# A change to a kernel

A Trainium2 kernel in raw Bass. Each change is traced through the code before it is run; then its result is given, and at the end why.

## The inputs

From the reference program:

~~~python
D_MODEL = 1024
BATCH = 1
SEQ = 256
DEPTH = 2
SSD_HEADS = 16
SSD_HEAD_DIM = 64
SSD_WIDTH = SSD_HEADS * SSD_HEAD_DIM
SSD_GROUPS = 4
SSD_STATE = 128
CONV_K = 4
SSD_CHUNK = 128
CONV_DIM = SSD_WIDTH + 2 * SSD_GROUPS * SSD_STATE
ATT_HEADS = 16
ATT_HEAD_DIM = 64
ATT_WIDTH = ATT_HEADS * ATT_HEAD_DIM
ATT_BRANCHES = ((128, 1), (512, 4), (2048, 16))
BAND_BLOCK = 128
MIX_WIDTH = SSD_WIDTH + ATT_WIDTH
IN_PROJ = SSD_WIDTH + CONV_DIM + SSD_HEADS + 3 * ATT_WIDTH
D_FF = 2816
EPS = 1e-6
DEPTH_2 = 1
CONV_DIM_2 = 512
CONV_WIDTH = 31
GLA_HEADS = 4
GLA_DK = 128
GLA_DV = 256
GLA_LOWRANK = 16
GLA_TAU = 16.0
GLA_CHUNK = 64
QK_DIM = GLA_HEADS * GLA_DK
V_DIM = GLA_HEADS * GLA_DV
N_BRANCH = 2
N_GROUPS = 4
EXPERTS_PER_GROUP = 8
N_EXPERTS = N_GROUPS * EXPERTS_PER_GROUP
TOP_K = 2
D_EXPERT = 512
N_MOD = 6
IN_SIZES = (2 * CONV_DIM_2, QK_DIM, QK_DIM, V_DIM, V_DIM, GLA_LOWRANK, N_BRANCH * D_MODEL)
_drawn_inputs = setup_inputs
def setup_inputs(seed=0):
    out = dict(first_inputs(seed))
    for name, value in second_inputs(seed + 1).items():
        if name != "x":
            out[name + "_2"] = value
    return out
def setup_inputs(seed=0):
    import zlib
    import numpy as np
    out = dict(_drawn_inputs(seed))
    spreads = {}
    factors = {'ffn1_norm': 3.5,
     'd_skip': 5.963,
     'ssd_norm': 3.205,
     'q_norm': 8.0,
     'k_norm': 8.0,
     'ffn2_norm': 5.293,
     'b_ada_2': 4.612,
     'g_norm1_2': 6.376,
     'b_dw_2': 64.0,
     'g_conv_ln_2': 64.0,
     'b_conv_ln_2': 200.0,
     'b_conv_pw_2': 157.92,
     'w_a2_2': 3.524,
     'b_a2_2': 34.582,
     'g_gla_norm_2': 8.0,
     'g_norm2_2': 5.044,
     'b_router_g_2': 22.965,
     'b_router_e_2': 80.078}
    for name, (base, spread) in spreads.items():
        noise = np.random.default_rng([zlib.crc32(name.encode()), seed]).standard_normal(out[name].shape)
        drawn = base * np.exp(spread * noise) if base else spread * noise
        out[name] = __import__('jax').numpy.asarray(drawn.astype(out[name].dtype))
    for name, factor in factors.items():
        out[name] = (out[name] * factor).astype(out[name].dtype)
    return out
~~~

## The kernel

This version passes the check below. Parts that the changes do not touch are left out, as marked.

~~~python
import itertools
from contextlib import ExitStack
import concourse.bass as bass
from concourse import mybir
import numpy as np
F32 = mybir.dt.float32
F32R = mybir.dt.float32r
U32 = mybir.dt.uint32
ALU = mybir.AluOpType
ACT = mybir.ActivationFunctionType
AX_X = mybir.AxisListType.X
P = 128
SEQ = 256
NT = SEQ // P
D = 1024
KD = D // P
DEPTH = 2
D_FF = 2816
NF = D_FF // P
# ... lines 20 to 32 left out
SLOTS = 4
SLOT = KD * BLK
SLOT_D = D
LOAD = 16
# ... lines 37 to 45 left out
CONV_W = 31
GH = 4
DK = 128
DV = 256
RANK = 16
# ... lines 51 to 53 left out
N_GROUPS = 4
PER_GROUP = 8
EXPERTS = N_GROUPS * PER_GROUP
# ... lines 57 to 60 left out
PIECES = 8
SH1, SC1, GA1, SH2, SC2, GA2, SHF, SCF = range(PIECES)
# ... lines 63 to 107 left out
def two_blocks(nc, d, out):
    fills = []
    slots, rows_d = [], []
    for l in range(DEPTH):
# ... lines 112 to 116 left out
        for j in range(8):
            fills += [(("qk", l, j), 1), (("bc", l, j), 1)]
        fills += [(("v", l, 0), 1), (("v", l, 1), 1), (("state", l), 2), (("v", l, 2), 1), (("off", l), 2),
                  (("v", l, 3), 1), (("qkt", l), 8), (("yt", l), 4), (("att", l), 2 * HEADS + 4),
                  (("mod", 4 * l + 1), 1), (("ffn", 2 * l + 1), NF)]
        slots += [(("ffn", 2 * l), NF), (("win", l), 24), (("wout", l), 8), (("ffn", 2 * l + 1), NF)]
# ... lines 123 to 129 stand in the diff
    fills += [(("r", 0), 1), ("cross", 1), (("r", 1), 1), ("o", GH), (("r", 2), 1), (("r", 3), 1), ("osum", 2)]
    fills += [(("gates", j), 1) for j in range(4)] + [("mean", 1), (("gates", 4), 1), ("var", 1)]
    fills += [(("gates", j), 1) for j in range(5, 8)]
    fills += [(("pwa", 0), 1), (("pwb", 0), 1), (("pwa", 1), 1), (("pwb", 1), 1), ("ygla", 4), (("norm", U1 + 1), 4), ("router", 2),
              ("count", 1), ("moe", 7 + EXPERTS // 2 * 16)]
    slots += [("win2", N_PROJ2), ("pw", 2), ("glao", 4), ("wout2", 4), ("moe", EXPERTS * CPE)]
    rows_d += [("moe", EXPERTS * CPE)]
    BLOCKS = ("xbc", "z", "qk", "v", "qk2", "v2", "pc", "r", "gates", "ygla", "pwb")
    FILL, RING, ROWD = Order(fills), Order(slots), Order(rows_d)
    AF = attention_fills()
    ctx = ExitStack()
    with ctx:
        def sb(name, shape, dt=F32):
            return ctx.enter_context(nc.sbuf_tensor(name, shape, dt))
        def sem(name):
            return ctx.enter_context(nc.semaphore(name))
        with nc.sbuf_tensor("ring", [P, SLOTS, SLOT], F32) as ring, \
                nc.sbuf_tensor("ring_d", [P, SLOTS, SLOT_D], F32) as ring_d, \
                nc.sbuf_tensor("arena", [P, ARENA], F32) as arena:
# ... lines 149 to 152 left out
        with nc.sbuf_tensor("pad_z", [P, rings + A_Z], F32), nc.sbuf_tensor("in_z", [P, SLOT], F32R) as in_z:
            pass
        with nc.sbuf_tensor("pad_v2", [P, rings + A_V2], F32), nc.sbuf_tensor("in_v2", [P, KD, SEQ], F32R) as in_v2, \
                nc.sbuf_tensor("in_pc", [P, KD, SEQ], F32R) as in_pc, \
                nc.sbuf_tensor("in_rT", [P, KD, SEQ], F32R) as in_rT, \
                nc.sbuf_tensor("pad_osq", [P, A_OSQ - A_RT - KD * SEQ + SHIFT_U2], F32), \
                nc.sbuf_tensor("u2l", [P, KD, SEQ], F32R) as u2l:
            pass
        ring_low = sb("ring_low", [P, SLOTS, SLOT], F32R)
        ring_d_low = sb("ring_d_low", [P, SLOTS, SLOT_D], F32R)
# ... lines 163 to 179 left out
        A_OUT = low_at[0]
# ... lines 181 to 194 left out
        xnT = sb("xnT", [P, KD, SEQ])
# ... lines 196 to 205 left out
        wa2 = sb("wa2", [RANK, GH * DK])
        wr = sb("wr", [P, KD, N_GROUPS + EXPERTS])
        br = sb("br", [P, N_GROUPS + EXPERTS])
        mod = sb("mod", [P, PIECES, KD])
# ... lines 210 to 237 left out
        after = at[0]
# ... lines 239 to 245 left out
        after = at[0]
# ... lines 247 to 285 left out
        a1T = part([SEQ])
# ... lines 287 to 289 left out
        lev_e = part([2, GH * SEQ])
# ... lines 291 to 294 left out
        attn = part([2 * GH, P])
# ... lines 296 to 300 left out
        zpad = part([NC2, SEQ + CONV_W - 1])
# ... lines 302 to 305 left out
        rg = graw
        rgs = bcum
# ... lines 308 to 318 stand in the diff
        garow = graw.rearrange("p a b -> p (a b)")
        shrow = lev_qk[:, 1, :]
        rows_d2 = nc.dram_tensor("rows_scratch", [PIECES * KD + 3 * KD, P], F32, kind="Internal").ap()
# ... lines 322 to 356 left out
        rows = arena[:, A_OUT:A_OUT + 4 * P].rearrange("p (a b) -> p a b", a=4)
# ... lines 358 to 370 left out
        loaded = [sem(f"loaded{s}") for s in range(SLOTS)]
# ... lines 372 to 374 left out
        filled = sem("filled")
        drained = [sem(f"drained{b}") for b in range(4)]
        acc_free = sem("acc_free")
        acc_half = sem("acc_half")
        x_ready = sem("x_ready")
# ... lines 380 to 434 left out
        merged_ready = sem("merged_ready")
# ... lines 436 to 441 stand in the diff
        rows_out = sem("rows_out")
# ... lines 443 to 476 left out
        def wait_filled(eng, m):
            eng.wait_ge(filled, fill_count(m))
        def wait_slot_read(eng, n0, i=0, j=0):
            n = n0 + j
            eng.wait_ge(freed[n % SLOTS], i + (n // SLOTS + 1))
        def wait_drained(eng, m0, i=0, j=0):
            m = m0 + j
            eng.wait_ge(drained[m % 4], i + (m // 4 + 1))
        PAIRS = KD // 2
        X_PAIRS = PAIRS * (U1 - 1)
# ... lines 487 to 489 left out
        def bank_of(m):
            return misc[:, m % 4, :]
        def wait_summed(eng, n0, i, j):
            n = n0 + j
            eng.wait_ge(freed_d[n % SLOTS], i + (n // SLOTS + 1))
        def block_part(n):
            return ring[:, n % SLOTS, :].rearrange("p (k f) -> p k f", k=KD)
        KH = KD // 2
# ... lines 498 to 504 left out
        def wait_split(eng, sems, n0, i=0, j=0):
            eng.wait_ge(sems[(n0 + j) % SLOTS], i + split_count(n0 + j))
        def wait_split_d(eng, sems, n0, i=0, j=0):
# ... lines 508 to 573 left out
        def _(sp):
# ... lines 575 to 599 left out
            def ffn(f):
# ... lines 601 to 672 left out
        def _(pe):
# ... lines 674 to 677 left out
            def claim_bank(m0, i=0, j=0):
                m = m0 + j
                if m >= 4 or not isinstance(i, int):
                    pe.wait_ge(drained[m % 4], i + m // 4)
                return bank_of(m)
# ... lines 683 to 685 left out
            def turn(m0, src, groups):
                for q in groups:
# ... lines 688 to 693 left out
                    mm.then_inc(filled, 1)
# ... lines 695 to 699 left out
            def rows_again():
                m0 = FILL["rows"]
                for q in range(4):
# ... lines 703 to 706 left out
                    mm.then_inc(filled, 1)
            def idle_products(count):
                for _ in range(count):
                    pe.matmul(acc[:, 0, 0:P], ones[:, :], ones[:, :], start=True, stop=True, skip_group_check=True)
# ... lines 711 to 737 left out
                return mm
# ... lines 739 to 746 stand in the diff
                cs = slice(0, P)
                if u:
# ... lines 749 to 752 left out
                    first_block(u, parts, b).then_inc(filled, 1)
# ... lines 754 to 772 left out
                mm.then_inc(filled, 1)
            def gate_up(m0, n0, u, i, c, row_within=False):
# ... lines 775 to 788 left out
                mm.then_inc(filled, 1)
            def down_turned(m0, n0, d0, f, i, c, start, stop, between=()):
# ... lines 791 to 796 left out
                for k in range(KD):
                    ks = slice(k * P, (k + 1) * P)
# ... lines 799 to 830 left out
            def ffn(f, a, u, pieces=()):
# ... lines 832 to 1096 left out
            def modulation(p):
                pe.wait_ge(ada_ready, p + 1)
                b = claim_bank(FILL["mod", p])
                for k in range(KD):
                    mm = pe.matmul(b[:, k:k + 1], adas[p % 2][:, k * P:(k + 1) * P], ones[:, 0:1], start=True, stop=True)
                mm.then_inc(filled, 1)
            def w_in2():
# ... lines 1104 to 1122 stand in the diff
                    else:
                        toks_split(FILL["v2", k - 4], 4 + k)
# ... lines 1125 to 1138 left out
            def pairs(k):
                if k == len(LEVELS):
                    for j in range(4):
                        wait_drained(pe, FILL["qk2", j])
                else:
                    pe.wait_ge(lev_qk_ready, k + 1)
                for t in range(NT):
# ... lines 1146 to 1154 left out
                    mm.then_inc(filled, 1)
            def cross():
# ... lines 1157 to 1162 left out
                mm.then_inc(filled, 1)
            def attended():
# ... lines 1165 to 1170 left out
                for h in range(GH):
# ... lines 1172 to 1179 left out
                    mm.then_inc(filled, 1)
            def squares():
                for h in range(GH):
                    wait_drained(pe, FILL["o"] + h)
                for q in range(2):
# ... lines 1185 to 1189 left out
                    mm.then_inc(filled, 1)
            def moment(k, name, src):
# ... lines 1192 to 1195 left out
                mm.then_inc(filled, 1)
            def conv_branch():
                pe.wait_ge(zs_ready, 1)
                for j in range(2):
# ... lines 1200 to 1202 left out
                    for q in range(2):
# ... lines 1204 to 1208 left out
                                               start=(k == 0), stop=(k == NC2 - 1))
                        mm.then_inc(freed[n % SLOTS] if q else filled, 1)
# ... lines 1211 to 1227 stand in the diff
                    pe.wait_ge(w2_low, W2_SPLIT.index(30 + r) + 1)
                    pe.wait_ge(merged_ready, r + 1)
                def part_of(r, kk, c):
                    k = 2 * r + kk
                    cs = slice(c * 512, (c + 1) * 512)
                    wh = w2_high_home(W2_SPLIT.index(30 + r)).rearrange("p k f -> p (k f)")\
# ... lines 1234 to 1265 left out
            def turns_and_router():
# ... lines 1267 to 1271 left out
                def logits(half):
                    for k in range(half * KD // 2, (half + 1) * KD // 2):
                        if k % 2 == 0:
                            wait_drained(pe, FILL["norm", U1 + 1] + k // 2)
# ... lines 1276 to 1435 left out
            def params():
                pe.wait_ge(params_in, N_PARAMS * 16)
                for i, n in enumerate((N_COLA, N_COLA, P, N_COLC)):
                    b = claim_bank(FILL["params"] + i)
                    pe.transpose(b[:, 0:n], rows[0:n, i, :], ident[0:n, 0:n]).then_inc(filled, 1)
# ... lines 1441 to 1445 left out
            for l in range(DEPTH):
                if not l:
                    turn_rows(0)
                    idle_products(10)
                ffn(2 * l, 4 * l, 3 * l, (4,) if l else ())
                if not l:
                    modulation(0)
                ssd_and_projections(l, 4 * l + 1)
# ... lines 1454 to 1463 stand in the diff
            turns_and_router()
# ... lines 1465 to 1473 left out
        def _(pool):
# ... lines 1475 to 1479 left out
            def rows_for_steps(l):
# ... lines 1481 to 1483 left out
                for k in range(KD):
                    pool.wait_ge(x_ready, PAIRS * 3 * l + k // 2 + 1)
                    ins = pool.tensor_scalar(xn[:, k, :], xT[:, k, :], cola[:, l, C_MIX + k:C_MIX + k + 1], None, ALU.mult)
                ins.then_inc(xn_ready, 1)
            for j in range(SLOTS):
                pool.wait_ge(loaded[j], LOAD)
            for j in range(2):
                pool.wait_ge(loaded_d[j], LOAD)
# ... lines 1492 to 1496 left out
            for l in range(DEPTH):
                for col, src in ((C_FFN1, line(d["ffn1_norm"][l])), (C_MIX, line(d["mix_norm"][l])),
# ... lines 1499 to 1502 left out
                    pool.dma_start(rows[col:col + k, l, :], src).then_inc(params_in, 16)
                for col, name in ((C_QN, "q_norm"), (C_KN, "k_norm")):
                    src = d[name][l:l + 1, :].unsqueeze(1).to_broadcast([1, 2, HD])
                    pool.dma_start(rows[col:col + 1, l, :].rearrange("a (b c) -> a b c", b=2), src).then_inc(params_in, 16)
            for col, src in ((B_ADA, d["b_ada_2"][0]), (B_ADA + 48, d["b_ada_f_2"]), (B_C, d["c_2"][0]),
# ... lines 1508 to 1511 left out
                pool.dma_start(rows[col:col + src.shape[0], 2, :], src).then_inc(params_in, 16)
# ... lines 1513 to 1524 left out
            for p in range(PIECES):
# ... lines 1526 to 1528 left out
                for k in range(KD):
# ... lines 1530 to 1532 left out
                    if k == 0:
                        if p >= 2:
                            pool.wait_ge(filled, fill_count(FILL["mod", p - 2]))
                        if p and p % 2 == 0:
                            pool.wait_ge(hid_low, NF * (p // 2) + 4)
# ... lines 1538 to 1548 left out
            pool.dma_start(rows_d2[0:PIECES * KD, :], modt[0:PIECES * KD, 0:P]).then_inc(rows_out, 16)
            pool.dma_start(rows_d2[PIECES * KD:, :], modt[0:3 * KD, P:2 * P]).then_inc(rows_out, 16)
# ... lines 1551 to 1562 left out
        def _(act):
# ... lines 1564 to 1572 left out
            act.wait_ge(first_turned, 1)
# ... lines 1574 to 1579 stand in the diff
                act.activation(xsc[:, 1, :], x[:, 1, :], ACT.Square, accum_out=ss[:, 1:2]).then_inc(act_step, 1)
                n[0] += 1
                act.wait_ge(act_step, n[0])
                act.wait_ge(var_ready, 1)
# ... lines 1584 to 1589 stand in the diff
                xh = rows_at[u][0]
                if u:
                    for k in range(KD):
                        act.wait_ge(x_ready, PAIRS * (u - 1) + k // 2 + 1)
# ... lines 1594 to 1596 left out
                for q in range(4):
                    wait_filled(act, FILL["norm", u] + q)
# ... lines 1599 to 1613 left out
            def rms(u, after_it):
# ... lines 1615 to 1618 left out
                act.activation(row_rstd[:, :], acc[:, 0, 0:SEQ], ACT.Copy).then_inc(row_ready, 1)
            def high_block(n0, i, j):
                s = (n0 + j) % SLOTS
                act.wait_ge(loaded[s], i * LOAD + LOAD * ((n0 + j) // SLOTS + 1))
                act.activation(high_b[:, s, :], ring[:, s, :], ACT.Copy).then_inc(high_in[s], 1)
            def high_rows(d0, i, c):
                s = (d0 + c) % SLOTS
                act.wait_ge(loaded_d[s], i * LOAD + LOAD * ((d0 + c) // SLOTS + 1))
                act.activation(high_r[:, s, :], ring_d[:, s, :], ACT.Copy).then_inc(high_in_d[s], 1)
# ... lines 1628 to 1642 left out
            def ffn(f, u):
# ... lines 1644 to 1814 left out
            def out_high_piece(l, k):
                r = k // 2
                n = RING["wout", l] + r
                if k % 2 == 0:
                    act.wait_ge(loaded[n % SLOTS], LOAD * (n // SLOTS + 1))
# ... lines 1820 to 1823 left out
                act.activation(out_high(k), rows_part(n)[:, k % 2, :], ACT.Copy).then_inc(out_high_in, 1)
            def attention(l):
                m0 = FILL["att", l]
                scale = HD ** -0.5
                def values_turned(q):
                    m = m0 + AF["Y", q]
                    wait_filled(act, m)
                    act.activation(xl[:, 2 * q:2 * q + 2, :], bank_of(m).rearrange("p (a b) -> p a b", a=2),
                                   ACT.Copy).then_inc(y_high, 1)
                for h in range(HEADS + 2):
# ... lines 1834 to 1840 left out
                    if h >= 2:
                        hh = h - 2
                        m = m0 + AF["T", hh]
                        wait_filled(act, m)
                        if hh >= 2:
                            act.wait_ge(av_done, HEADS * l + hh - 1)
                        act.activation(pT[:, hh % 2, :], bank_of(m)[:, 0:3 * P], ACT.Copy).then_inc(pt_ready, 1)
# ... lines 1848 to 1852 left out
            def evac(m, n, dst, src_n, func=ACT.Copy, scale=1.0):
                wait_slot_read(act, n)
                act.activation(dst, bank_of(m).rearrange("p (a b) -> p a b", a=2), func, scale=scale)\
                    .then_inc(drained[m % 4], 1)
# ... lines 1857 to 1913 stand in the diff
                    wait_filled(act, m)
# ... lines 1915 to 1931 stand in the diff
                    if j == 6:
# ... lines 1933 to 1937 left out
                        ins.then_inc(zs_ready, 1)
# ... lines 1939 to 1946 stand in the diff
                    s = n % SLOTS
                    wait_pair(act, half, i, x)
                    act.activation(high_b[:, s, :], ring[:, s, :], ACT.Copy).then_inc(high_in[s], 1)
                def high_d(i, half, c):
                    s = (ROWD["moe"] + c) % SLOTS
                    wait_pair_d(act, half, i, c)
                    act.activation(high_r[:, s, :], ring_d[:, s, :], ACT.Copy).then_inc(high_in_d[s], 1)
                def copy3(i, j, dst, src):
                    act.activation(dst, src, ACT.Copy).then_inc(drained[(M0 + j) % 4], 1)
# ... lines 1956 to 1973 left out
                def tokens(i, groups, turn_=0):
                    for q in groups:
                        wait_pair_filled(act, i, F_TOKENS[q] if turn_ == 0 else q - 3)
                        act.activation(ue[:, 2 * q:2 * q + 2, :, 0:CAP],
                                       bank_of(M0 + TOKENS[q])[:, 0:2 * P].rearrange("p (a b c) -> p a b c", a=2, b=2),
                                       ACT.Copy).then_inc(ue_high, 1)
# ... lines 1980 to 2038 left out
            for l in range(DEPTH):
# ... lines 2040 to 2045 left out
                if not l:
                    for i, dst in enumerate((cola[:, 0, :], cola[:, 1, :], colb[:, :], colc[:, :])):
                        m = FILL["params"] + i
                        wait_filled(act, m)
                        act.activation(dst, bank_of(m)[:, 0:dst.shape[1]], ACT.Copy).then_inc(drained[m % 4], 1)
# ... lines 2051 to 2063 left out
                for g in range(2):
                    high_block(RING["ffn", 2 * l + 1], 0, g)
# ... lines 2066 to 2085 stand in the diff
            turned(FILL["norm", U1 + 1], range(4), xnT, 0, lambda k: gains[:, 1, k:k + 1])
            act.wait_ge(var_ready, 2)
# ... lines 2088 to 2090 left out
            for x_ in range(4):
                b = RING["moe"] + x_
                act.wait_ge(loaded[b % SLOTS], LOAD * (b // SLOTS + 1))
                act.activation(high_b[:, b % SLOTS, :], ring[:, b % SLOTS, :], ACT.Copy).then_inc(high_in[b % SLOTS], 1)
# ... lines 2095 to 2115 left out
        def _(dve):
# ... lines 2117 to 2123 left out
            def link(ins):
                after_step(step(ins))
# ... lines 2126 to 2144 left out
            def norm(u, gain, shift=None):
                dve.tensor_tensor_reduce(xsc[:, 0, :], x[:, 0, :], x[:, 0, :], 1.0, 0.0, ALU.mult, ALU.add,
                                         ss[:, 0:1]).then_inc(var_ready, 1)
                modulation(4 * DEPTH - 1)
# ... lines 2149 to 2154 stand in the diff
                xh, xl = rows_at[u]
                if u:
                    for k in range(KD):
                        dve.wait_ge(xh_ready, tiles_before(u) + k + 1)
                        dve.scalar_tensor_tensor(out=xl[:, k, :], in0=xT[:, k, :], scalar=gain(k),
                                                 in1=xh[:, k, :].bitcast(F32), op0=ALU.mult, op1=ALU.subtract)\
# ... lines 2161 to 2213 left out
            def ffn(f, u, pieces=()):
# ... lines 2215 to 2223 left out
                def chunk(i, j, more_, first_=False):
# ... lines 2225 to 2227 left out
                    dve.wait_ge(filled, i * 4 + fill_count(m0 + j))
# ... lines 2229 to 2244 left out
                with dve.Fori(0, (NF - 2) // 4 - 1) as i:
                    for j in range(2, 6):
# ... lines 2247 to 2252 stand in the diff
                    return add_turned(u + 1, 0.5, lambda: wait_summed(dve, d0, 0, NF - 1), pieces[1:])
                for q in range(4):
                    wait_drained(dve, FILL["rows"] + q)
                add_x(u + 1, lambda t: half_rstd[:, t:t + 1], lambda: wait_summed(dve, d0, 0, NF - 1), pieces[1:])
            def add_turned(u, factor, wait_last, between=()):
                for q in range(PAIRS):
# ... lines 2259 to 2265 left out
                    ks = slice(2 * q, 2 * q + 2)
                    dve.scalar_tensor_tensor(out=xT[:, ks, :], in0=accT[:, ks, :], scalar=factor, in1=xT[:, ks, :],
                                             op0=ALU.mult, op1=ALU.add).then_inc(x_ready, 1)
                dve.wait_ge(x_ready, PAIRS * u)
                dve.nop().then_inc(acc_free, 1)
            def add_x(u, factor, wait_last, between=()):
                for c in range(2):
# ... lines 2273 to 2283 left out
                    dve.nop().then_inc(x_ready, 1)
# ... lines 2285 to 2287 left out
            def ssd_and_projections(l):
                n0 = RING["win", l]
                sums(3 * l + 1)
                def low_w_block(b):
                    n = n0 + 8 + b
                    wait_split(dve, high_in, n)
                    dve.tensor_tensor(ring_low[:, n % SLOTS, :], ring[:, n % SLOTS, :],
                                      high_w(b).bitcast(F32), ALU.subtract).then_inc(low_in[n % SLOTS], 1)
# ... lines 2296 to 2529 left out
            def low_of(b):
                n = RING["win2"] + W2_SPLIT[b]
                dve.wait_ge(w2_high, b + 1)
                dve.tensor_tensor(ring_low[:, n % SLOTS, :], ring[:, n % SLOTS, :],
# ... lines 2534 to 2546 stand in the diff
                    wait_filled(dve, m)
                    for hh in range(2):
                        h = 2 * q + hh
                        ins = dve.tensor_scalar(graw[:, h, :], bank_of(m)[:, hh * SEQ:(hh + 1) * SEQ],
                                                colb[:, B_A2 + h:B_A2 + h + 1], None, ALU.add)
                    ins.then_inc(drained[m % 4], 1)
                for q in range(2):
                    wait_drained(dve, FILL["a2"] + q)
# ... lines 2555 to 2597 left out
            def branches():
# ... lines 2599 to 2609 stand in the diff
                    for k, c in itertools.islice(taps, n):
                        if k == 0:
                            last[c] = step(dve.tensor_scalar(zc[:, c, :], zpad[:, c, 0:SEQ], colc[:, c:c + 1],
# ... lines 2613 to 2620 left out
                for k in range(len(LEVELS) + 1):
# ... lines 2622 to 2624 left out
                    if k == 4:
# ... lines 2626 to 2629 left out
                        dve.nop().then_inc(pc_read, 1)
                    if k >= 4:
                        convolve(8)
                    for t in range(NT):
                        m = FILL["pairs", k] + t
                        wait_filled(dve, m)
                        dve.copy_predicated(attn[:, t * GH:(t + 1) * GH, :],
                                            masks[:, k:k + 1, :].bitcast(U32).to_broadcast([P, GH, P]),
                                            bank_of(m).rearrange("p (a b) -> p a b", a=GH))\
                            .then_inc(drained[m % 4], 1)
# ... lines 2640 to 2660 stand in the diff
                    dve.tensor_scalar(rg[:, 2 * q:2 * q + 2, :], bank_of(m).rearrange("p (a b) -> p a b", a=2),
                                      1.0 / DV, EPS, ALU.mult, ALU.add).then_inc(drained[m % 4], 1)
                for q in range(2):
# ... lines 2664 to 2696 stand in the diff
                o4 = oT.rearrange("p (h c) s -> p h c s", h=GH)
# ... lines 2698 to 2700 left out
                for k in range(KD):
                    ins = dve.scalar_tensor_tensor(out=oT[:, k, :], in0=oT[:, k, :],
                                                   scalar=colb[:, B_GLA + k:B_GLA + k + 1], in1=rT[:, k, :],
# ... lines 2704 to 2713 stand in the diff
                for q in range(4):
# ... lines 2715 to 2719 left out
                    for c in range(2):
                        k = 2 * q + c
                        ins = dve.scalar_tensor_tensor(out=merged[:, k, :], in0=bank_of(m)[:, c * SEQ:(c + 1) * SEQ],
# ... lines 2723 to 2729 stand in the diff
                    wait_slot_read(dve, RING["glao"] + q)
                    wait_drained(dve, FILL["pwa", 0] + q)
                    dve.tensor_tensor(osq[:, ks, :], bank_of(m).rearrange("p (a b) -> p a b", a=2),
                                      gT[:, KD + 2 * q:KD + 2 * q + 2, :], ALU.mult).then_inc(drained[m % 4], 1)
                    wait_drained(dve, m)
                    link(dve.tensor_tensor(merged[:, ks, :], merged[:, ks, :], osq[:, ks, :], ALU.add))
# ... lines 2736 to 2743 stand in the diff
                s = step(dve.memset(comb.rearrange("p a b -> p (a b)"), 0.0))
# ... lines 2745 to 2747 left out
                for c in range(2):
# ... lines 2749 to 2759 left out
                    dve.nop().then_inc(x_ready, 1)
# ... lines 2761 to 2766 left out
            def routing():
                n36 = N_GROUPS + EXPERTS
                for t in range(NT):
                    m = FILL["router"] + t
                    wait_filled(dve, m)
                    dve.scalar_tensor_tensor(out=logit[:, t, :], in0=bank_of(m)[:, 0:n36], scalar=rstd[:, t:t + 1],
                                             in1=br[:, :], op0=ALU.mult, op1=ALU.add).then_inc(drained[m % 4], 1)
# ... lines 2774 to 2976 left out
            def final():
                for t in range(NT):
                    dve.wait_ge(std_ready, U1 + 3 + t)
# ... lines 2980 to 2991 left out
            for l in range(DEPTH):
# ... lines 2993 to 3015 left out
                for g in range(2):
                    low_block(RING["ffn", 2 * l + 1], 0, g)
                add_turned(3 * l + 2, 1.0, lambda: wait_slot_read(dve, RING["wout", l] + 7))
# ... lines 3019 to 3029 stand in the diff
            inverse_rms(U1 + 1)
# ... lines 3031 to 3071 left out
~~~

## The check

Each version is built for the chip and then run in the instruction-level simulator with its race detector on. The run must end, and the outputs must be finite and agree with the reference within bounds. A version can fail by a data race, a semaphore race, a deadlock, NaN or inf, wrong values, a read of memory that it has not written, or a refusal by the build. The simulator fills memory that was never written with NaN and refuses most reads of bytes that still belong to an earlier tile.

## Change 1, to the kernel above

~~~diff
--- before.py
+++ after.py
@@ -123,7 +123,7 @@
         rows_d += [(("ffn", 2 * l), NF), (("ffn", 2 * l + 1), NF)]
     U1 = 3 * DEPTH
     A1 = 4 * DEPTH
-    fills += [("rows", 4), (("mod", 6), 1), (("mod", 7), 1), (("norm", U1), 4), ("modt", 1), ("shift", 1), ("a1", 1), (("qk2", 0), 1), ("a2", 2)]
+    fills += [("rows", 4), (("mod", 6), 1), (("mod", 7), 1), ("shift", 1), ("modt", 1), (("norm", U1), 4), ("a1", 1), ("a2", 2), (("qk2", 0), 1)]
     fills += [(("qk2", j), 1) for j in range(1, 4)]
     for k in range(len(LEVELS) + 1):
         fills += [(("pc" if k < 4 else "v2", k % 4), 1), (("pairs", k), 2)]
@@ -308,11 +308,11 @@
         modt = arena[:, 0:2 * P]
         u2h = u2_rows[:, SHIFT_U2:SHIFT_U2 + KD * SEQ].rearrange("p (a b) -> p a b", a=KD)
         osq = q2k2
-        W2_SPLIT = (1, 2, 3, 4, 5, 6, 7, 8, 9, 10, 11, 14, 15, 16, 17, 18, 19, 20, 21, 22, 23) + tuple(range(26, 34))
+        W2_SPLIT = tuple(range(24)) + tuple(range(26, 34))
         merged_h, merged_l = in_rT, in_v2
         def w2_high_home(b):
-            if b % 3 < 2:
-                a = ring_d_low[:, 2 * (b % 3):2 * (b % 3) + 2, :].rearrange("p a b -> p (a b)")
+            if b % 3 != 1:
+                a = ring_d_low[:, b % 3:b % 3 + 2, :].rearrange("p a b -> p (a b)")
             else:
                 a = (in_rT if W2_SPLIT[b] < 12 else in_pc).rearrange("p a b -> p (a b)")
             return a.rearrange("p (k f) -> p k f", k=KD)
@@ -436,6 +436,7 @@
         gains_ready = sem("gains_ready")
         modt_ready = sem("modt_ready")
         u2_high = sem("u2_high")
+        u2_low = sem("u2_low")
         w2_high = sem("w2_high")
         w2_low = sem("w2_low")
         pc_read = sem("pc_read")
@@ -739,8 +740,6 @@
             def norm(u):
                 pe.wait_ge(xsc_ready, 2)
                 turn(FILL["norm", u], xsc, range(4))
-                for q in range(4):
-                    wait_drained(pe, FILL["norm", u] + q)
             def first_gate_up(m0, n0, u):
                 xh, xl = rows_at[u]
                 b = claim_bank(m0)
@@ -1104,19 +1103,21 @@
                 n0 = RING["win2"]
                 b = claim_bank(FILL["a1"])
                 for k in range(KD):
+                    if k % 2 == 0:
+                        wait_drained(pe, FILL["norm", U1] + k // 2)
                     mm = pe.matmul(b[0:RANK, 0:SEQ], wa1[:, k, :], xnT[:, k, :], start=(k == 0), stop=(k == KD - 1))
                 mm.then_inc(filled, 1)
+                wait_drained(pe, FILL["a1"])
+                for q in range(2):
+                    b = claim_bank(FILL["a2"] + q)
+                    for hh in range(2):
+                        h = 2 * q + hh
+                        mm = pe.matmul(b[:, hh * SEQ:(hh + 1) * SEQ], wa2[:, h * DK:(h + 1) * DK], a1T[0:RANK, :],
+                                       start=True, stop=True)
+                    mm.then_inc(filled, 1)
+                pe.wait_ge(u2_low, 2)
                 for j in range(4):
                     cols_split(FILL["qk2", j], j)
-                    if j == 0:
-                        wait_drained(pe, FILL["a1"])
-                        for q in range(2):
-                            b = claim_bank(FILL["a2"] + q)
-                            for hh in range(2):
-                                h = 2 * q + hh
-                                mm = pe.matmul(b[:, hh * SEQ:(hh + 1) * SEQ], wa2[:, h * DK:(h + 1) * DK],
-                                               a1T[0:RANK, :], start=True, stop=True)
-                            mm.then_inc(filled, 1)
                 for k in range(len(LEVELS) + 1):
                     if k < 4:
                         cols_split(FILL["pc", k], 4 + k)
@@ -1211,17 +1212,19 @@
                 pe.wait_ge(og_ready, 1)
                 for j in range(4):
                     cols_split(FILL["ygla"] + j, 26 + j)
+            def shift_logits():
+                wait_drained(pe, FILL["mod", SH2])
+                b = claim_bank(FILL["shift"])
+                for k in range(KD):
+                    mm = pe.matmul(b[:, 0:N_GROUPS + EXPERTS], mod[:, SH2, k:k + 1].to_broadcast([P, P]),
+                                   wr[:, k, :], start=(k == 0), stop=(k == KD - 1))
+                mm.then_inc(filled, 1)
             def turned_columns():
                 pe.wait_ge(gains_ready, 1)
                 b = claim_bank(FILL["modt"])
                 pe.transpose(b[0:PIECES * KD, 0:P], mod[:, :, :].rearrange("p a b -> p (a b)"), ident)
                 pe.transpose(b[0:3 * KD, P:2 * P], gains[:, :, :].rearrange("p a b -> p (a b)"), ident)\
                     .then_inc(filled, 1)
-                b = claim_bank(FILL["shift"])
-                for k in range(KD):
-                    mm = pe.matmul(b[:, 0:N_GROUPS + EXPERTS], mod[:, SH2, k:k + 1].to_broadcast([P, P]),
-                                   wr[:, k, :], start=(k == 0), stop=(k == KD - 1))
-                mm.then_inc(filled, 1)
             def w_out2():
                 pe.wait_ge(acc_free, A1)
                 def parts_in(r):
@@ -1454,10 +1457,10 @@
                 attention_and_out(l, 4 * l + 2)
                 ffn(2 * l + 1, 4 * l + 3, 3 * l + 2, (6,) if l else (2, 3))
             modulation(4 * DEPTH - 1)
-            pe.wait_ge(x_ready, X_PAIRS + 1)
-            idle_products(16)
+            shift_logits()
+            turned_columns()
+            idle_products(4)
             norm(U1)
-            turned_columns()
             w_in2()
             conv_branch()
             w_out2()
@@ -1574,6 +1577,12 @@
             act.activation(first[:, :, :].rearrange("p a b -> p (a b)"), acc[:, 1, 512:512 + 2 * KD], ACT.Copy)\
                 .then_inc(first_ready, 1)
             act.wait_ge(first_ready, 1)
+            def columns_out():
+                m = FILL["modt"]
+                wait_filled(act, m)
+                act.activation(modt[0:PIECES * KD, 0:P], bank_of(m)[0:PIECES * KD, 0:P], ACT.Copy)
+                act.activation(modt[0:3 * KD, P:2 * P], bank_of(m)[0:3 * KD, P:2 * P], ACT.Copy)\
+                    .then_inc(drained[m % 4], 1)
             def norm(u, gain, dst=xnT, shift=None):
                 root_table(u)
                 act.wait_ge(x_ready, X_PAIRS + 2)
@@ -1584,6 +1593,7 @@
                 act.activation(std, ss, ACT.Sqrt, scale=1.0 / D, bias=eps).then_inc(std_ready, 1)
                 act.wait_ge(rstd_ready, u + 1)
                 act.activation(xsc[:, 1, :], x[:, 1, :], ACT.Copy, scale=rstd[:, 1:2]).then_inc(xsc_ready, 1)
+                columns_out()
                 if gain:
                     turned(FILL["norm", u], (0, 2), dst, 0, gain, shift)
             def rows_high(u, gain):
@@ -1857,57 +1867,62 @@
             def decay_exp(s):
                 act.wait_ge(lev_ready, s + 1)
                 act.activation(lev_e[:, s % 2, :], lev_e[:, s % 2, :], ACT.Exp, scale=1.0 / TAU).then_inc(lev_exp, 1)
+            def high_w2(b):
+                n0 = RING["win2"]
+                n = n0 + W2_SPLIT[b]
+                act.wait_ge(loaded[n % SLOTS], LOAD * (n // SLOTS + 1))
+                if b >= 3:
+                    wait_slot_read(act, n0 + W2_SPLIT[b - 3])
+                elif b < 2:
+                    wait_summed(act, ROWD["ffn", 2 * DEPTH - 1], 0, NF - 3)
+                if b == 13:
+                    act.wait_ge(pc_read, 1)
+                act.activation(w2_high_home(b).rearrange("p k f -> p (k f)"), ring[:, n % SLOTS, :], ACT.Copy)\
+                    .then_inc(w2_high, 1)
             def w_in2():
-                m, n0 = FILL["a1"], RING["win2"]
-                wait_filled(act, m)
-                act.activation(a1T[0:RANK, :], bank_of(m)[0:RANK, 0:SEQ], ACT.Copy).then_inc(drained[m % 4], 1)
+                n0 = RING["win2"]
                 def qk2_out(j):
                     evac(FILL["qk2", j], n0 + j, q2k2[:, 2 * j:2 * j + 2, :], 2, scale=DK ** -0.5 if j < 2 else 1.0)
                 def v2_out(j):
                     evac(FILL["v2", j], n0 + 8 + j, v2[:, :, j * BLK:(j + 1) * BLK], 2)
                 def r_out(j):
                     evac(FILL["r", j], n0 + 12 + j, rT[:, 2 * j:2 * j + 2, :], 2, ACT.Silu)
-                def high(b):
-                    n = n0 + W2_SPLIT[b]
-                    act.wait_ge(loaded[n % SLOTS], LOAD * (n // SLOTS + 1))
-                    if b >= 3:
-                        wait_slot_read(act, n0 + W2_SPLIT[b - 3])
-                    if b == 11:
-                        act.wait_ge(pc_read, 1)
-                    act.activation(w2_high_home(b).rearrange("p k f -> p (k f)"), ring[:, n % SLOTS, :], ACT.Copy)\
-                        .then_inc(w2_high, 1)
-                for q in (1, 3):
-                    wait_drained(act, FILL["norm", U1] + q)
-                act.activation(u2h, xnT[:, :, :], ACT.Copy).then_inc(u2_high, 1)
-                high(0)
-                high(1)
-                qk2_out(0)
-                high(2)
+                wait_filled(act, FILL["norm", U1] + 3)
+                for c in range(2):
+                    for q in range(2 * c, 2 * c + 2):
+                        wait_drained(act, FILL["norm", U1] + q)
+                    ks = slice(c * KH, (c + 1) * KH)
+                    act.activation(u2h[:, ks, :], xnT[:, ks, :], ACT.Copy).then_inc(u2_high, 1)
+                m = FILL["a1"]
+                wait_filled(act, m)
+                act.activation(a1T[0:RANK, :], bank_of(m)[0:RANK, 0:SEQ], ACT.Copy).then_inc(drained[m % 4], 1)
+                high_w2(2)
                 act.wait_ge(gl_ready, 1)
                 s = step(act.activation(lev_e[:, 0, :], lev_e[:, 0, :], ACT.Exp))
                 act.wait_ge(act_step, s)
                 act.activation(lev_e[:, 0, :], lev_e[:, 0, :], ACT.Ln, bias=1.0).then_inc(gl_log, 1)
+                qk2_out(0)
+                high_w2(3)
                 qk2_out(1)
-                high(3)
-                qk2_out(2)
-                high(4)
+                high_w2(4)
                 decay_exp(0)
                 decay_exp(1)
+                qk2_out(2)
+                high_w2(5)
                 qk2_out(3)
-                high(5)
+                high_w2(6)
                 for j in range(4):
                     evac(FILL["pc", j], n0 + 4 + j, pc[:, 2 * j:2 * j + 2, :], 2, ACT.Copy if j < 2 else ACT.Sigmoid)
                     decay_exp(j + 2)
-                    high(6 + j)
+                    high_w2(7 + j)
                 for j in range(4):
                     v2_out(j)
                     if j < 2:
                         decay_exp(j + 6)
-                    if j == 0:
-                        high(10)
-                high(11)
+                    if j < 3:
+                        high_w2(11 + j)
                 r_out(0)
-                high(12)
+                high_w2(14)
                 r_out(1)
                 for h in range(GH):
                     m = FILL["o"] + h
@@ -1915,17 +1930,17 @@
                     act.activation(osq[:, 2 * h:2 * h + 2, :], bank_of(m).rearrange("p (a b) -> p a b", a=2), ACT.Square)
                     act.activation(oT[:, 2 * h:2 * h + 2, :], bank_of(m).rearrange("p (a b) -> p a b", a=2),
                                    ACT.Copy).then_inc(drained[m % 4], 1)
-                high(13)
+                high_w2(15)
                 r_out(2)
-                high(14)
+                high_w2(16)
                 r_out(3)
-                high(15)
+                high_w2(17)
                 act.wait_ge(var2, 1)
                 act.activation(rgs, rg, ACT.Sqrt).then_inc(std2, 1)
                 for j in range(8):
                     evac(FILL["gates", j], n0 + 16 + j, gT[:, 2 * j:2 * j + 2, :], 2, ACT.Sigmoid)
-                    if j < 5:
-                        high(16 + j)
+                    if j < 6:
+                        high_w2(18 + j)
                     if j == 4:
                         act.wait_ge(var2, 2)
                         act.activation(mean, mean, ACT.Sqrt).then_inc(std2, 1)
@@ -1939,8 +1954,8 @@
                 wait_slot_read(act, n0 + 23)
                 act.wait_ge(og_ready, 1)
                 act.activation(u2h, oT, ACT.Copy).then_inc(u2_high, 1)
-                for b in range(21, 29):
-                    high(b)
+                for b in range(24, 32):
+                    high_w2(b)
             def gathered_experts():
                 def high(i, half, x):
                     n = RING["moe"] + 4 * half + x
@@ -2066,20 +2081,17 @@
                 root_table(3 * l + 2)
                 rows_high(3 * l + 2, lambda k: cola[:, l, C_FFN2 + k:C_FFN2 + k + 1])
                 ffn(2 * l + 1, 3 * l + 2)
+            high_w2(0)
             for q in range(4):
                 t, half = divmod(q, 2)
                 m = FILL["rows"] + q
                 wait_filled(act, m)
                 act.activation(x[:, t, half * 512:(half + 1) * 512], bank_of(m), ACT.Copy).then_inc(drained[m % 4], 1)
+            high_w2(1)
             wait_summed(act, ROWD["ffn", 2 * DEPTH - 1], 0, NF - 1)
             act.dma_start(masks.rearrange("p a b -> p (a b)"), d["masks"]).then_inc(masks_in, 16)
             norm(U1, lambda k: gains[:, 0, k:k + 1], shift=lambda k: mod[:, SH1, k:k + 1])
-            m = FILL["modt"]
-            wait_filled(act, m)
-            act.activation(modt[0:PIECES * KD, 0:P], bank_of(m)[0:PIECES * KD, 0:P], ACT.Copy)
-            act.activation(modt[0:3 * KD, P:2 * P], bank_of(m)[0:3 * KD, P:2 * P], ACT.Copy)\
-                .then_inc(drained[m % 4], 1)
-            wait_drained(act, m)
+            wait_drained(act, FILL["modt"])
             act.nop().then_inc(modt_ready, 1)
             w_in2()
             act.activation(stat[:, 56:58], konst[:, K_ID:K_ID + 2], ACT.Sqrt)
@@ -2149,6 +2161,14 @@
                 factors()
                 rms(u)
                 dve.tensor_scalar(xsc[:, 0, :], x[:, 0, :], rstd[:, 0:1], None, ALU.mult).then_inc(xsc_ready, 1)
+                m = FILL["shift"]
+                wait_filled(dve, m)
+                dve.tensor_tensor(br[:, :], br[:, :], bank_of(m)[:, 0:N_GROUPS + EXPERTS], ALU.add)\
+                    .then_inc(drained[m % 4], 1)
+                wait_drained(dve, m)
+                link(dve.memset(attn.rearrange("p a b -> p (a b)"), 0.0))
+                link(dve.memset(lev_e[:, 1, 0:P], 1.0))
+                link(dve.memset(zpad[:, :, 0:CONV_W - 1], 0.0))
                 if gain:
                     turned(FILL["norm", u], (1, 3), xnT, 0, gain, shift)
             def rows_low(u, gain):
@@ -2247,6 +2267,8 @@
                         chunk(i, j, True)
                 for c in range(NF - 4, NF):
                     chunk(0, c, c < NF - 2 or f < 2 * DEPTH - 1)
+                if f == 2 * DEPTH - 1:
+                    low_of(0)
                 for p in pieces[:1]:
                     modulation(p)
                 if f < 2 * DEPTH - 1:
@@ -2534,13 +2556,12 @@
                                   w2_high_home(b).rearrange("p k f -> p (k f)").bitcast(F32), ALU.subtract)\
                     .then_inc(w2_low, 1)
             def decays2():
-                link(dve.memset(attn.rearrange("p a b -> p (a b)"), 0.0))
-                link(dve.memset(lev_e[:, 1, 0:P], 1.0))
-                link(dve.memset(zpad[:, :, 0:CONV_W - 1], 0.0))
-                dve.wait_ge(u2_high, 1)
-                dve.tensor_tensor(u2l[:, :, :], xnT[:, :, :], u2h.bitcast(F32), ALU.subtract)
-                low_of(0)
                 low_of(1)
+                for c in range(2):
+                    dve.wait_ge(u2_high, c + 1)
+                    ks = slice(c * KH, (c + 1) * KH)
+                    dve.tensor_tensor(u2l[:, ks, :], xnT[:, ks, :], u2h[:, ks, :].bitcast(F32), ALU.subtract)\
+                        .then_inc(u2_low, 1)
                 flat = graw.rearrange("p h s -> p (h s)")
                 for q in range(2):
                     m = FILL["a2"] + q
@@ -2599,11 +2620,12 @@
                 level(0, 0)
                 level(1, 0)
                 low_of(3)
+                low_of(4)
                 for j in range(4):
                     wait_drained(dve, FILL["qk2", j])
                 level(0, 1)
                 level(1, 1)
-                low_of(4)
+                low_of(5)
                 last = [0] * NC2
                 taps = iter([(k, c) for k in range(CONV_W) for c in range(NC2)])
                 def convolve(n):
@@ -2640,21 +2662,21 @@
                         wait_drained(dve, m)
                     if k + 2 <= len(LEVELS):
                         level(k + 2, 1)
-                    if k < 6:
-                        low_of(5 + k)
+                    if k < 8:
+                        low_of(6 + k)
                 convolve(12)
                 m = FILL["cross"]
                 wait_filled(dve, m)
                 dve.tensor_copy(across.rearrange("p a b -> p (a b)"), bank_of(m)).then_inc(drained[m % 4], 1)
-                low_of(11)
+                low_of(14)
                 convolve(16)
-                low_of(12)
+                low_of(15)
                 convolve(8)
                 for h in range(GH):
                     wait_drained(dve, FILL["o"] + h)
-                low_of(13)
+                low_of(16)
                 convolve(16)
-                low_of(14)
+                low_of(17)
                 for q in range(2):
                     m = FILL["osum"] + q
                     wait_filled(dve, m)
@@ -2664,33 +2686,33 @@
                     wait_drained(dve, FILL["osum"] + q)
                 dve.nop().then_inc(var2, 1)
                 convolve(12)
-                low_of(15)
+                low_of(18)
                 convolve(12)
-                low_of(16)
+                low_of(19)
                 convolve(CONV_W * NC2)
                 for c in range(NC2):
                     after_step(last[c])
                 dve.nop().then_inc(z_out, 1)
-                low_of(17)
+                low_of(20)
                 m = FILL["mean"]
                 wait_filled(dve, m)
                 dve.tensor_scalar(mean, bank_of(m)[:, 0:SEQ], 1.0 / CW2, None, ALU.mult).then_inc(drained[m % 4], 1)
                 wait_drained(dve, m)
                 link(dve.tensor_tensor(zc, zc, mean.unsqueeze(1).to_broadcast([P, NC2, SEQ]), ALU.subtract))
                 dve.tensor_tensor(zsq, zc, zc, ALU.mult).then_inc(z_out, 1)
-                low_of(18)
+                low_of(21)
                 m = FILL["var"]
                 wait_filled(dve, m)
                 dve.tensor_scalar(mean, bank_of(m)[:, 0:SEQ], 1.0 / CW2, EPS, ALU.mult, ALU.add)\
                     .then_inc(drained[m % 4], 1)
                 wait_drained(dve, m)
                 dve.nop().then_inc(var2, 1)
-                low_of(19)
+                low_of(22)
                 dve.wait_ge(std2, 2)
                 link(dve.reciprocal(mean, mean))
                 dve.tensor_tensor(zc, zc, mean.unsqueeze(1).to_broadcast([P, NC2, SEQ]), ALU.mult)\
                     .then_inc(zn_ready, 1)
-                low_of(20)
+                low_of(23)
                 link(dve.reciprocal(rg, rgs))
                 for j in range(4):
                     wait_drained(dve, FILL["r", j])
@@ -2704,10 +2726,10 @@
                                                    op0=ALU.mult, op1=ALU.mult)
                 ins.then_inc(og_ready, 1)
                 wait_slot_read(dve, RING["win2"] + 23)
-                dve.wait_ge(u2_high, 2)
+                dve.wait_ge(u2_high, 3)
                 dve.tensor_tensor(u2l[:, :, :], oT, u2h.bitcast(F32), ALU.subtract)
-                low_of(21)
-                low_of(22)
+                low_of(24)
+                low_of(25)
             def merge():
                 for j in range(8):
                     wait_drained(dve, FILL["gates", j])
@@ -2723,7 +2745,7 @@
                                                        scalar=colb[:, B_PW + k:B_PW + k + 1], in1=gT[:, k, :],
                                                        op0=ALU.add, op1=ALU.mult)
                     ins.then_inc(drained[m % 4], 1)
-                low_of(23)
+                low_of(26)
                 for q in range(4):
                     m = FILL["ygla"] + q
                     ks = slice(2 * q, 2 * q + 2)
@@ -2736,8 +2758,8 @@
                     link(dve.tensor_copy(merged_h[:, ks, :], merged[:, ks, :]))
                     dve.tensor_tensor(merged_l[:, ks, :], merged[:, ks, :], merged_h[:, ks, :].bitcast(F32),
                                       ALU.subtract).then_inc(merged_ready, 1)
-                    low_of(24 + q)
-                low_of(28)
+                    low_of(27 + q)
+                low_of(31)
                 for e in range(EXPERTS):
                     s = step(dve.memset(rank[:, e:e + 1], float(EXPERTS - e)))
                 dve.tensor_tensor(join, ident[:, 0:CAP], ident[:, CAP:P], ALU.add).then_inc(zero_ready, 1)
@@ -3019,11 +3041,6 @@
                 rows_low(3 * l + 2, lambda k: cola[:, l, C_FFN2 + k:C_FFN2 + k + 1])
                 ffn(2 * l + 1, 3 * l + 2, (6,) if l else (2, 3))
             norm(U1, lambda k: gains[:, 0, k:k + 1], shift=lambda k: mod[:, SH1, k:k + 1])
-            m = FILL["shift"]
-            wait_filled(dve, m)
-            dve.tensor_tensor(br[:, :], br[:, :], bank_of(m)[:, 0:N_GROUPS + EXPERTS], ALU.add)\
-                .then_inc(drained[m % 4], 1)
-            wait_drained(dve, m)
             decays2()
             branches()
             merge()
~~~

### Trace

1. Diff in order.
 - `fills`: shift, modt, norm, a2, qk2_0 renumbered.
 - `W2_SPLIT`: 29 entries become 32; homes rotate on `b % 3`.
 - New semaphore `u2_low`.
 - PE `norm`: drain waits dropped.
 - PE `w_in2`: a1 waits pairwise, a2 goes before qk2, and `u2_low` is awaited.
 - `shift_logits` is split off, and both column products precede norm. Idle products drop from 16 to 4 without the `x_ready` wait.
 - ACT: `columns_out` inside norm, `high_w2` hoisted, u2h in halves, high indices shifted.
 - DVE: shift drain and three memsets inside norm, `low_of(0)` at the end of the last FFN, `low_of(1)` at the start of `decays2`, later `low_of` indices shifted, u2l in halves.

2. Fill order against PE order. Call the first rows fill R. Then mod6 is R+4, mod7 R+5, shift R+6, modt R+7, norm R+8..R+11, a1 R+12, a2 R+13 and R+14, qk2_0 R+15. PE issues modulation(7), shift, modt, norm, a1, a2, qk2. The orders agree.

3. Can the four banks lock up? Norm 2 (R+10) needs shift drained. DVE drains shift before its `turned`. Norm 3 (R+11) needs modt drained, and ACT does that in `columns_out()` before its `turned`. Pipe norm 0 and 1 need mod6 and mod7, both drained by DVE earlier. qk2_2 (R+17) needs a2_0, drained by DVE in `decays2`, which does not need qk2. No cycle appears.

4. `idle_products(4)` writes `acc[:, 0, 0:P]`, and the `x_ready` wait is gone. Could DVE still be reading acc in `add_x`? PE first passes `pe.wait_ge(gains_ready, 1)`. The scale piece SCF is number 7, and DVE `modulation(4 * DEPTH - 1)` runs in norm after `add_x`. The increment of `gains_ready` is in left-out lines, but a gain built from piece 7 cannot come earlier. That closes with the DVE queue being strict FIFO.

5. Homes. b=0 uses `ring_d_low` slots 0,1; b=2 uses slots 2,3; b=1 uses `in_rT`. The last FFN rows are numbered 66..87. `wait_summed(..., NF - 3)` is row 85, slot 1, count 22, so rows 84 and 85 are done and slots 0,1 are free. b=2 runs after the `NF - 1` wait (row 87). From b=3 on, `wait_slot_read(act, n0 + W2_SPLIT[b - 3])` frees the same home. b=10 is the last in `in_rT`; b=13 is the first in `in_pc`, guarded by `pc_read`. What the FFN keeps in the `in_rT` bytes is left out, so the early b=1 write is not decided.

6. u2 halves. Each half waits `u2_high` c+1 on DVE and increments `u2_low`; PE waits for 2. The later wait becomes 3, matching the third increment by ACT. `wait_filled(act, FILL["norm", U1] + 3)` puts u2h after every turn out of xsc.

7. The memsets of attn, lev_e and zpad now run before PE has turned xsc. Their bytes against xsc are in left-out lines. The same goes for the modt write at `arena[:, 0:2 * P]`. Neither is decided here.

8. Does each block get exactly one `low_of`? PE's wait is by count: `pe.wait_ge(w2_low, W2_SPLIT.index(30 + r) + 1)`. In the passing code r=3 gives index 28, so count 29 is needed. The printed old calls are 0, 3, 4, 5+k for k=0..5 (5..10), 11, 12, 13, 14, 15, 16, 17, 18, 19, 20, 21, 22, 23, 24+q for q=0..3, and 28. That is 27 calls; exactly 1 and 2 are missing. Without them the old kernel could never reach 29, so they must be made in left-out lines, and between `low_of(0)` and `low_of(3)` for the counts to match their blocks. Those lines are not touched by the diff.

9. New printed calls: `low_of(0)` in the FFN, `low_of(1)` in `decays2`, 3, 4, 5, 6+k for k=0..7 (6..13), 14..17, 18, 19, 20, 21, 22, 23, 24, 25, 26, 27+q (27..30), 31. That is 31 calls covering all but 2. The untouched lines still make their two calls, 1 and 2. The total is 33 for 32 entries, and block 1 is split twice. The diff has no line that takes a call away from that stretch.

10. Following DVE: after `low_of(0)` `w2_low` is 1, after the first `low_of(1)` it is 2, then u2l in halves takes `u2_low` to 2. PE now runs block 0 (count 1) and block 1 (count 2). Block 1 is n=153 (win2 starts at 2·76=152), slot 1. PE reads `ring_low[:, 1, :]` for qk2_1.

11. The repeated `low_of(1)` waits only `dve.wait_ge(w2_high, b + 1)`, value 2, already met. It writes `ring_low[:, 1, :]` again and increments to 3. Nothing in `low_of` waits for PE to be done with block 1. Writer and reader of slot 1 are unordered. If that block is freed first, the repeated call also reads `ring[:, 1, :]` while SP may be loading block 5 there.

12. A second effect: block 2 on PE waits for count 3, and the repeated call supplies it. PE may then read `ring_low[:, 2, :]` before `low_of(2)` writes it. Every later wait is likewise one increment early: at block 3 count 4 comes from `low_of(2)`. So even identical rewritten values in slot 1 would not save the ordering.

13. Could the extra count instead hang something? Waits on `w2_low` are ≥, and an extra increment only releases early. The DVE loop does not starve PE: pairs(k) needs block 4+k, and low 5+k is issued before it. So the effect is lost ordering, not a block.

14. Other new reads: shift_logits reads `mod[:, SH2]` after `wait_drained(pe, FILL["mod", SH2])`, and `wr` is constant. br is updated by DVE before routing. These hold.

15. Weighing: the deciding finding is the repeated split of block 1, inferred from the passing code needing 29 increments while printing 27. It breaks order between DVE's ring_low writes and PE's reads on slots 1 and 2, for every schedule, since no semaphore remains between them. Wrong or stale low parts would follow only after that. The placements of in_rT, xsc and modt are undecided and rank below. The forecast is a data race reported on the low weight ring in the second block's input projection.

Verdict before the run: it fails with a data race (chance of passing: 14 in 100).

### Result

The version passed the check. It also gave the right result on a Trainium2 chip.

## Why change 1 passed

A near version failed with a data race:

~~~text
RaceCondition: Single-core race (core 0)
READ(xnT) without proper synchronization with prior op WRITE(xnT) which is Activation instruction #781, but this READ is only synchronized with Activation instructions through #780.
Prior Instruction I-11525 : ACT Activation wait:S[filled]>=249 out=[dt.float32@xnT_set:[[2048, 128], [1, 256]]] in=[dt.float32@misc_set:[[2048, 128], [1, 256]], dt.float32@mod_set:[[64, 128], [1, 1]], dt.float32@gains_set:[[24, 128], [1, 1]], 0] func=ActivationFunctionType.Identity 
[cut]
~~~

From that version to this one:

~~~diff
--- before.py
+++ after.py
@@ -1888,6 +1888,8 @@
                 def r_out(j):
                     evac(FILL["r", j], n0 + 12 + j, rT[:, 2 * j:2 * j + 2, :], 2, ACT.Silu)
+                wait_filled(act, FILL["norm", U1] + 3)
                 for c in range(2):
-                    wait_drained(act, FILL["norm", U1] + 2 * c + 1)
+                    for q in range(2 * c, 2 * c + 2):
+                        wait_drained(act, FILL["norm", U1] + q)
                     ks = slice(c * KH, (c + 1) * KH)
                     act.activation(u2h[:, ks, :], xnT[:, ks, :], ACT.Copy).then_inc(u2_high, 1)
~~~

The place most easily broken is ACT's read of `xnT` into `u2h`. ACT turns column groups 0 and 2 itself, `turned(FILL["norm", u], (0, 2), ...)`, while DVE turns 1 and 3. The old kernel waited only on `for q in (1, 3)`, yet was safe: the `modt` copies were issued after `norm(...)`, and `wait_drained(act, m)` on them also covered ACT's earlier writes, since ScalarE is strict FIFO.

The change moves those copies into `columns_out()`, before `turned`, so `wait_drained(act, FILL["modt"])` no longer covers them. What keeps the order now is `for q in range(2 * c, 2 * c + 2): wait_drained(act, FILL["norm", U1] + q)`, which includes ACT's own groups.

The near version waited on `2 * c + 1` only. Its message fits this: an Activation write of `xnT` is #781, and the read is synchronized only through #780. The printed part does not name the reading instruction; the repaired waits stand directly before ACT's copy into `u2h`, and that points to it. Group 0 wrote #781: it is the first Activation instruction after the `modt` copies that `wait_drained(act, FILL["modt"])` covers. The rule, from the message and the repair together, is that the checker demands a completion wait or an explicit drain even between two ScalarE instructions when the later one reads what the earlier one wrote. The added `wait_filled` on group 3 is not tied to this message; its need is not shown. The near version on a chip: not run.

The trace in hindsight. Steps 8, 9, 11 and 12 went wrong. In the `decays2` hunk `low_of(1)` is an unchanged context line; only `low_of(0)` above it is removed. Step 8 left it out of the old calls, counting 27. The old kernel prints 28 calls, lacking only block 2, against the 29 that PE needs. The new one prints 31 calls, again lacking only block 2, against 32 entries. One unseen call makes both totals right, so no block is split twice, and the races on slots 1 and 2 in steps 11 and 12, repeated in step 15, do not exist. The counts in step 10 are right, but its "first" `low_of(1)` is the only one. The passing version has no such fault. Reading that line's diff mark would have shown this.

Step 6 checked `u2_high` and `u2_low` counts but never asked what orders ACT's own `xnT` writes before the `u2h` copy, although step 1 had noted that `columns_out` moved into norm. Step 13's conclusion of no hang is consistent with the run, but its extra increment is not real.

To carry over. When an instruction whose completion wait also covered earlier writes on its engine is moved ahead of them, check that each later same-engine read has its own wait. When counting calls across a diff, take context lines into both totals.
